# Moving the TensorE mean-of-squares matmuls for the FFN norm and the KV norm behind the first projection group of each stage

A Trainium2 kernel in raw Bass, reviewed for correctness before it was run.

## The reference

~~~python
import jax, jax.numpy as jnp
from jax import lax
import numpy as np
D_MODEL = 1024
BATCH = 1
SEQ = 256
DEPTH = 2
DEC_BATCH = 8
DEC_SEQ = 4
PAST_LEN = 2048
PAGE_SIZE = 128
N_A_LAYERS = DEPTH // 2
N_B_LAYERS = DEPTH - N_A_LAYERS
N_DENSE = (DEPTH + 1) // 2
N_MOE = DEPTH // 2
CONV_CH = D_MODEL
CONV_W = 31
HEAD_DIM = 64
N_HEADS = D_MODEL // HEAD_DIM
N_KV_HEADS = 4
GROUP = N_HEADS // N_KV_HEADS
WINDOW = 128
BLOCK = WINDOW
NUM_BUCKETS = 32
MAX_DISTANCE = 128
D_FF = 2816
N_EXPERTS = 8
TOP_K = 2
D_FF_EXPERT = 3584
EPS = 1e-6
kernel_name = 'yoco_conformer_swa_sink_moe_step'
def rms_norm(x, g):
    xf = x.astype(jnp.float32)
    y = xf * lax.rsqrt(jnp.mean(xf * xf, axis=-1, keepdims=True) + EPS)
    return (y * g.astype(jnp.float32)).astype(x.dtype)
def layer_norm(x, g, b):
    xf = x.astype(jnp.float32)
    mu = jnp.mean(xf, axis=-1, keepdims=True)
    xc = xf - mu
    var = jnp.mean(xc * xc, axis=-1, keepdims=True)
    y = xc * lax.rsqrt(var + EPS) * g.astype(jnp.float32) + b.astype(jnp.float32)
    return y.astype(x.dtype)
def t5_bucket(dist):
    n = np.maximum(dist, 0)
    max_exact = NUM_BUCKETS // 2
    large = max_exact + (np.log(np.maximum(n, 1) / max_exact) / np.log(MAX_DISTANCE / max_exact)
                         * (NUM_BUCKETS - max_exact)).astype(np.int32)
    large = np.minimum(large, NUM_BUCKETS - 1)
    return np.where(n < max_exact, n, large).astype(np.int32)
def rel_bias_heads(rel_bias, dist):
    q_len, s_len = dist.shape
    b = jnp.take(rel_bias, jnp.asarray(t5_bucket(dist)), axis=0).astype(jnp.float32)
    return jnp.transpose(b, (2, 0, 1)).reshape(N_KV_HEADS, GROUP, q_len, s_len)
def sink_attend(s, sinks, v, eq):
    sink = sinks.astype(jnp.float32).reshape(N_KV_HEADS, GROUP)[:, :, None, None]
    m = jnp.maximum(jnp.max(s, axis=-1, keepdims=True), sink)
    p = jnp.exp(s - m)
    denom = jnp.sum(p, axis=-1, keepdims=True) + jnp.exp(sink - m)
    return jnp.einsum(eq, (p / denom).astype(v.dtype), v)
def swa_prompt(q, k, v, sinks, rel_bias):
    B, T = q.shape[0], q.shape[1]
    nb = T // BLOCK
    qb = q.reshape(B, nb, BLOCK, N_KV_HEADS, GROUP, HEAD_DIM)
    def band(t):
        tb = t.reshape(B, nb, BLOCK, N_KV_HEADS, HEAD_DIM)
        prev = jnp.pad(tb, ((0, 0), (1, 0), (0, 0), (0, 0), (0, 0)))[:, :-1]
        return jnp.concatenate([prev, tb], axis=2)
    kb, vb = band(k), band(v)
    s = jnp.einsum('bnqkgd,bnskd->bnkgqs', qb, kb).astype(jnp.float32) * (HEAD_DIM ** -0.5)
    dist = np.arange(BLOCK)[:, None] + BLOCK - np.arange(2 * BLOCK)[None, :]
    valid = (dist >= 0) & (dist < WINDOW)
    first = (np.arange(nb)[:, None, None] == 0) & (np.arange(2 * BLOCK)[None, None, :] < BLOCK)
    valid = valid[None] & ~first
    s = s + rel_bias_heads(rel_bias, dist)
    s = jnp.where(valid[None, :, None, None], s, -jnp.inf)
    o = sink_attend(s, sinks, vb, 'bnkgqs,bnskd->bnqkgd')
    return o.reshape(B, T, N_HEADS * HEAD_DIM)
def swa_sample(q, kc, vc, sinks, rel_bias):
    Bd, S = q.shape[0], q.shape[1]
    s = jnp.einsum('bqkgd,bskd->bkgqs', q, kc).astype(jnp.float32) * (HEAD_DIM ** -0.5)
    dist = np.arange(S)[:, None] + WINDOW - np.arange(WINDOW + S)[None, :]
    valid = (dist >= 0) & (dist < WINDOW)
    s = s + rel_bias_heads(rel_bias, dist)
    s = jnp.where(valid, s, -jnp.inf)
    o = sink_attend(s, sinks, vc, 'bkgqs,bskd->bqkgd')
    return o.reshape(Bd, S, N_HEADS * HEAD_DIM)
def conv_module(x, prev, g_norm, w_pw1, b_pw1, w_dw, b_dw, g_ln, b_ln, w_pw2, b_pw2):
    h = rms_norm(x, g_norm)
    u = h @ w_pw1 + b_pw1
    a, gt = jnp.split(u, 2, axis=-1)
    u = a * jax.nn.sigmoid(gt)
    full = jnp.concatenate([prev, u], axis=1)
    c = lax.conv_general_dilated(full, w_dw[:, None, :], window_strides=(1,), padding='VALID',
                                 dimension_numbers=('NWC', 'WIO', 'NWC'),
                                 feature_group_count=CONV_CH) + b_dw
    c = jax.nn.silu(layer_norm(c, g_ln, b_ln))
    return x + c @ w_pw2 + b_pw2, full[:, -(CONV_W - 1):]
def dense_swiglu(x, g, w_gate, w_up, w_down):
    h = rms_norm(x, g)
    return x + (jax.nn.silu(h @ w_gate) * (h @ w_up)) @ w_down
def moe_swiglu(x, g, w_router, w_eg, w_eu, w_ed):
    h = rms_norm(x, g)
    hf = h.reshape(-1, D_MODEL)
    logits = (hf @ w_router).astype(jnp.float32)
    top_v, top_i = lax.top_k(logits, TOP_K)
    gates = jax.nn.softmax(top_v, axis=-1)
    combine = jnp.einsum('tk,tke->te', gates,
                         jax.nn.one_hot(top_i, N_EXPERTS, dtype=jnp.float32)).astype(h.dtype)
    y = jnp.zeros_like(hf)
    for e in range(N_EXPERTS):
        he = jax.nn.silu(hf @ w_eg[e]) * (hf @ w_eu[e])
        y = y + combine[:, e:e + 1] * (he @ w_ed[e])
    return x + y.reshape(x.shape)
def trunk(x, conv_prev, k_win, v_win, P):
    N, T = x.shape[0], x.shape[1]
    h = x
    conv_out = []
    k = v = kc = vc = None
    for l in range(DEPTH):
        if l < N_A_LAYERS:
            prev = (jnp.zeros((N, CONV_W - 1, CONV_CH), x.dtype) if conv_prev is None else conv_prev[l])
            h, st = conv_module(h, prev, P['g_conv_norm'][l], P['w_pw1'][l], P['b_pw1'][l],
                                P['w_dw'][l], P['b_dw'][l], P['g_ln'][l], P['b_ln'][l],
                                P['w_pw2'][l], P['b_pw2'][l])
            conv_out.append(st)
        else:
            j = l - N_A_LAYERS
            if j == 0:
                hk = rms_norm(h, P['g_kv_norm'])
                kv = (hk @ P['w_kv']).reshape(N, T, 2, N_KV_HEADS, HEAD_DIM)
                k = rms_norm(kv[:, :, 0], P['g_k_norm'])
                v = kv[:, :, 1]
                if k_win is not None:
                    kc = jnp.concatenate([k_win, k], axis=1)
                    vc = jnp.concatenate([v_win, v], axis=1)
            hq = rms_norm(h, P['g_attn_norm'][j])
            q = rms_norm((hq @ P['w_q'][j]).reshape(N, T, N_KV_HEADS, GROUP, HEAD_DIM), P['g_q_norm'][j])
            if k_win is None:
                o = swa_prompt(q, k, v, P['sinks'][j], P['rel_bias'])
            else:
                o = swa_sample(q, kc, vc, P['sinks'][j], P['rel_bias'])
            h = h + o @ P['w_o'][j]
        if l % 2 == 0:
            i = l // 2
            h = dense_swiglu(h, P['g_ffn_norm'][i], P['w_gate'][i], P['w_up'][i], P['w_down'][i])
        else:
            i = l // 2
            h = moe_swiglu(h, P['g_moe_norm'][i], P['w_router'][i], P['w_e_gate'][i],
                           P['w_e_up'][i], P['w_e_down'][i])
    if k_win is None:
        k_new, v_new = k[:, -WINDOW:], v[:, -WINDOW:]
    else:
        k_new, v_new = kc[:, -WINDOW:], vc[:, -WINDOW:]
    return h, jnp.stack(conv_out), k_new, v_new
def setup_inputs(seed: int = 0) -> dict:
    key = jax.random.key(seed)
    ks = iter(jax.random.split(key, 40))
    def nrm(shape, scale):
        return jax.random.normal(next(ks), shape, jnp.float32) * scale
    def gain(shape):
        return 1.0 + nrm(shape, 0.02)
    HD = N_HEADS * HEAD_DIM
    return {
        'x_prompt': nrm((BATCH, SEQ, D_MODEL), 1.0),
        'x_sample': nrm((DEC_BATCH, DEC_SEQ, D_MODEL), 1.0),
        'state_conv': nrm((N_A_LAYERS, DEC_BATCH, CONV_W - 1, CONV_CH), 0.5),
        'cache_k_win': nrm((DEC_BATCH, WINDOW, N_KV_HEADS, HEAD_DIM), 1.0),
        'cache_v_win': nrm((DEC_BATCH, WINDOW, N_KV_HEADS, HEAD_DIM), 1.0),
        'g_conv_norm': gain((N_A_LAYERS, D_MODEL)),
        'w_pw1': nrm((N_A_LAYERS, D_MODEL, 2 * CONV_CH), D_MODEL ** -0.5),
        'b_pw1': nrm((N_A_LAYERS, 2 * CONV_CH), 0.02),
        'w_dw': nrm((N_A_LAYERS, CONV_W, CONV_CH), CONV_W ** -0.5),
        'b_dw': nrm((N_A_LAYERS, CONV_CH), 0.02),
        'g_ln': gain((N_A_LAYERS, CONV_CH)),
        'b_ln': nrm((N_A_LAYERS, CONV_CH), 0.02),
        'w_pw2': nrm((N_A_LAYERS, CONV_CH, D_MODEL), CONV_CH ** -0.5),
        'b_pw2': nrm((N_A_LAYERS, D_MODEL), 0.02),
        'g_kv_norm': gain((D_MODEL,)),
        'w_kv': nrm((D_MODEL, 2 * N_KV_HEADS * HEAD_DIM), D_MODEL ** -0.5),
        'g_k_norm': gain((HEAD_DIM,)),
        'g_attn_norm': gain((N_B_LAYERS, D_MODEL)),
        'w_q': nrm((N_B_LAYERS, D_MODEL, HD), D_MODEL ** -0.5),
        'g_q_norm': gain((N_B_LAYERS, HEAD_DIM)),
        'sinks': nrm((N_B_LAYERS, N_HEADS), 1.0),
        'w_o': nrm((N_B_LAYERS, HD, D_MODEL), HD ** -0.5),
        'rel_bias': nrm((NUM_BUCKETS, N_HEADS), 0.5),
        'g_ffn_norm': gain((N_DENSE, D_MODEL)),
        'w_gate': nrm((N_DENSE, D_MODEL, D_FF), D_MODEL ** -0.5),
        'w_up': nrm((N_DENSE, D_MODEL, D_FF), D_MODEL ** -0.5),
        'w_down': nrm((N_DENSE, D_FF, D_MODEL), D_FF ** -0.5),
        'g_moe_norm': gain((N_MOE, D_MODEL)),
        'w_router': nrm((N_MOE, D_MODEL, N_EXPERTS), D_MODEL ** -0.5),
        'w_e_gate': nrm((N_MOE, N_EXPERTS, D_MODEL, D_FF_EXPERT), D_MODEL ** -0.5),
        'w_e_up': nrm((N_MOE, N_EXPERTS, D_MODEL, D_FF_EXPERT), D_MODEL ** -0.5),
        'w_e_down': nrm((N_MOE, N_EXPERTS, D_FF_EXPERT, D_MODEL), D_FF_EXPERT ** -0.5),
    }
def reference(x_prompt, x_sample, state_conv, cache_k_win, cache_v_win,
              g_conv_norm, w_pw1, b_pw1, w_dw, b_dw, g_ln, b_ln, w_pw2, b_pw2,
              g_kv_norm, w_kv, g_k_norm,
              g_attn_norm, w_q, g_q_norm, sinks, w_o, rel_bias,
              g_ffn_norm, w_gate, w_up, w_down,
              g_moe_norm, w_router, w_e_gate, w_e_up, w_e_down):
    P = dict(g_conv_norm=g_conv_norm, w_pw1=w_pw1, b_pw1=b_pw1, w_dw=w_dw, b_dw=b_dw,
             g_ln=g_ln, b_ln=b_ln, w_pw2=w_pw2, b_pw2=b_pw2,
             g_kv_norm=g_kv_norm, w_kv=w_kv, g_k_norm=g_k_norm,
             g_attn_norm=g_attn_norm, w_q=w_q, g_q_norm=g_q_norm, sinks=sinks, w_o=w_o,
             rel_bias=rel_bias,
             g_ffn_norm=g_ffn_norm, w_gate=w_gate, w_up=w_up, w_down=w_down,
             g_moe_norm=g_moe_norm, w_router=w_router, w_e_gate=w_e_gate,
             w_e_up=w_e_up, w_e_down=w_e_down)
    y_prompt, conv_p, k_p, v_p = trunk(x_prompt, None, None, None, P)
    y_sample, conv_s, k_s, v_s = trunk(x_sample, state_conv, cache_k_win, cache_v_win, P)
    return (y_prompt, y_sample, conv_p, conv_s, k_p, k_s, v_p, v_s)
_drawn_inputs = setup_inputs
def setup_inputs(seed=0):
    import zlib
    import numpy as np
    out = dict(_drawn_inputs(seed))
    spreads = {}
    factors = {'g_kv_norm': 8.09,
     'g_attn_norm': 27.073,
     'g_q_norm': 35.761,
     'sinks': 18.446,
     'g_ffn_norm': 3.633,
     'b_ln': 2.754,
     'g_moe_norm': 8.0}
    for name, (base, spread) in spreads.items():
        noise = np.random.default_rng([zlib.crc32(name.encode()), seed]).standard_normal(out[name].shape)
        drawn = base * np.exp(spread * noise) if base else spread * noise
        out[name] = __import__('jax').numpy.asarray(drawn.astype(out[name].dtype))
    for name, factor in factors.items():
        out[name] = (out[name] * factor).astype(out[name].dtype)
    return out
~~~

## The kernel before

This version passed the check below.

Parts that the change does not touch are left out, as marked.

~~~python
from contextlib import ExitStack
import numpy as np
import concourse.bass as bass
from concourse import mybir
F32 = mybir.dt.float32
F32R = mybir.dt.float32r
I32 = mybir.dt.int32
ALU = mybir.AluOpType
ACT = mybir.ActivationFunctionType
AX = mybir.AxisListType
P = 128
D = 1024
KT_D = D // P
SEQ, NB, DS = 256, 8, 4
NS = NB * DS
T = SEQ + NS
TT = [(0, 128), (128, 128), (256, NS)]
CW = 31
HD, NH, NKV, GR = 64, 16, 4, 4
WIN = 128
FF, FE, NE, TOP_K = 2816, 3584, 8, 2
FT = FF // P
FH = FT // 2
EPS = 1e-6
MASKED = -1e30
UNIT = 2048
BPU = UNIT // P
CH = 256
NCH = FE // CH
UPE = 3 * NCH
LAND, RING = 6, 4
RAW = 4
SLOTS = 128
PASSES = -(-T // SLOTS)
PLACE_AT = 4
GATHER_AT = 11
SUMS_AT = 5
PICKS_AT = 9
NOT_HERE = 4096.0
DVE_CHANNELS = [0, 2, 4, 6]
PE_CHANNELS = [1, 3, 5, 7]
CONV_BEHIND = {3: 0, 5: 1, 7: 2}
TAPS_BEHIND = [9, 3, 3, 33, 3, 33, 3]
TAPS = 8
FILL = 5
GROUPS = [range(a, min(a + TAPS, CW)) for a in range(0, CW, TAPS)]
DOWN_UNITS = -(-KT_D * FH // BPU)
U_PW1 = 0
U_PW2 = U_PW1 + KT_D
U_GU = [U_PW2 + KT_D // 2, 0]
U_DOWN = [U_GU[0] + FH, 0]
U_GU[1] = U_DOWN[0] + DOWN_UNITS
U_DOWN[1] = U_GU[1] + FH
U_K = U_DOWN[1] + DOWN_UNITS
U_V = U_K + 1
U_Q = U_V + 1
U_O = U_Q + KT_D // 2
DENSE = U_O + KT_D // 2
DOWN_LAST = KT_D * FH - BPU * (DOWN_UNITS - 1)
VEC = {}
# ... lines 61 to 66 left out
NVEC = _at
CON = {}
# ... lines 69 to 73 left out
NCON = _at
NREL = 33
RLEN = 384
def build(nc, io):
    with ExitStack() as ctx:
        def sb(name, shape, dt=F32, stack=ctx):
            return stack.enter_context(nc.sbuf_tensor(name, shape, dt))
        def sem(name):
            return ctx.enter_context(nc.semaphore(name))
        bank = [ctx.enter_context(nc.psum_tensor(f"bank{i}", [P, 512], F32)) for i in range(8)]
        STAT, MEAN = bank[7], bank[6]
# ... lines 85 to 87 left out
        X = sb("X", [P, KT_D, T])
# ... lines 89 to 122 left out
        QZ = raw_flat[:, 0:16 * 64].rearrange("p (n b r) -> p n b r", n=2, b=NB)
# ... lines 124 to 181 left out
        v_done, v_ready, in_kc, in_vc = sem("v_done"), sem("v_ready"), sem("in_kc"), sem("in_vc")
        in_bias = [sem("in_bias0"), sem("in_bias1")]
        sc_done, s_ready, nm_ready, es_arg, p_ready, pn_ready = (
            sem(n) for n in ("sc_done", "s_ready", "nm_ready", "es_arg", "p_ready", "pn_ready"))
        pT_done, pT_ready, pv_done, o_hi_ready, o_ready = (
            sem(n) for n in ("pT_done", "pT_ready", "pv_done", "o_hi_ready", "o_ready"))
        kq_copied = sem("kq_copied")
        qz_zero, kq_scaled, rt_done, rt_ready = (sem(n) for n in ("qz_zero", "kq_scaled", "rt_done", "rt_ready"))
        qz_ready, kc_ready, in_bias_s = sem("qz_ready"), sem("kc_ready"), sem("in_bias_s")
        wo_done, x_attn = sem("wo_done"), sem("x_attn")
        hm_ready, lg_done, lg_ready, htok_done, htok_ready, ex_ready, sel_ready, pos_done, route_ready = (
            sem(n) for n in ("hm_ready", "lg_done", "lg_ready", "htok_done", "htok_ready", "ex_ready",
                             "sel_ready", "pos_done", "route_ready"))
        h_stored, rt_inverse, htok_scaled, rows_placed, rows_ready, gates_ready, xt_ready, oe_hi_ready, zero_made, pick_zero, zero_stored, rows_seen, gate_kept = (
            sem(n) for n in ("h_stored", "rt_inverse", "htok_scaled", "rows_placed", "rows_ready", "gates_ready",
                             "xt_ready", "oe_hi_ready", "zero_made", "pick_zero",
                             "zero_stored", "rows_seen", "gate_kept"))
        P_ready, gathered, xe_hi_ready, xe_ready, PT_done, PT_ready = (
            sem(n) for n in ("P_ready", "gathered", "xe_hi_ready", "xe_ready", "PT_done", "PT_ready"))
        esilu_ready, he_ready, heT_done, heT_hi_ready, heT_ready = (
            sem(n) for n in ("esilu_ready", "he_ready", "heT_done", "heT_hi_ready", "heT_ready"))
        oe_ready, oe_lo_ready, y_done, y_added, y_placed, y_free, y_loaded, back_ready = (
            sem(n) for n in ("oe_ready", "oe_lo_ready", "y_done", "y_added", "y_placed", "y_free", "y_loaded", "back_ready"))
        stored, conv_stored, kv_stored = sem("stored"), sem("conv_stored"), sem("kv_stored")
        STEPS = [(0, 0), (0, 1), (1, 0), (1, 1), None, (2, 0), (2, 1), (3, 0), (3, 1)]
        TURNS = [0]
        for _step in STEPS:
            TURNS.append(TURNS[-1] + (2 if _step is None else _step[1] + 1))
        owner = [i for i in range(len(STEPS)) for _ in range(TURNS[i + 1] - TURNS[i])]
        OUT_STEPS = [i for i, _step in enumerate(STEPS) if _step is None or _step[0] % 2 == 1]
        FIRST_UNITS = [(0, 0), (0, 1), (1, 0), (1, 1)]
        def sample_out(rows, ng, i):
            return bank[6][rows, 256 * ng:256 * ng + 256].rearrange("p (b i g t) -> p i g b t", b=NB, i=2, g=GR)[:, i]
        def sample_rows(dst, rows, ng):
            return dst[rows, GR * ng:GR * ng + GR, SEQ:T].rearrange("p g (b t) -> p g b t", b=NB)
        def unit_read(n):
            if n < U_PW2:
                return used, n + 1
            if n < U_GU[0]:
                return pw2_done, 2 * (n - U_PW2) + 2
            for half in range(2):
                before = KT_D + (FH + DOWN_UNITS - 1) * half
                if n < U_DOWN[half]:
                    return used, before + n - U_GU[half] + 1
                if n < U_DOWN[half] + DOWN_UNITS - 1:
                    return used, before + FH + n - U_DOWN[half] + 1
                if n == U_DOWN[half] + DOWN_UNITS - 1:
                    return down_done, KT_D * (half + 1)
            if n == U_K:
                return kq_done, 2
            if n == U_V:
                return v_done, 1
            if n < U_O:
                return kq_done, 2 + 2 * (n - U_Q) + 2
            return wo_done, 2 * (n - U_O) + 2
        USED_BEFORE = KT_D + 2 * (FH + DOWN_UNITS - 1)
        def added(q, k):
            return (KT_D - 2) * (q - 2) + k
        def h_number(a, k):
            return KT_D * a + k if a < 3 else 3 * KT_D + 2 * k + (a - 3)
        P_HOME = [0, 1, 2, 0, None, 1, 2, 0, 1]
        def probs(s):
            w = (STEPS[s][1] + 1) * P
            if P_HOME[s] == 2:
                return P3[:, :, 0:w]
            return S[:, P_HOME[s], 0:GR * w].rearrange("p (g s) -> p g s", g=GR)
        def toeplitz(head, n_heads, rows, first, cols):
            per_head = P * RLEN
            return bass.AP(tensor=io["rel_rows"].tensor, offset=head * per_head + first,
                           ap=[[RLEN - 1, rows], [per_head, n_heads], [1, cols]])
        h_rows = nc.dram_tensor("h_rows", [T + SLOTS, D], F32, kind="Internal").ap()
        y_rows = nc.dram_tensor("y_rows", [T + SLOTS, D], F32, kind="Internal").ap()
        block = ctx.enter_context(nc.Block())
        @block.sync
        def _(sp):
            for i in range(4):
                sp.dma_start(X[:, 2 * i:2 * i + 2, :], io["x"][:, 2 * i:2 * i + 2, :]).then_inc(in_x[i], 16)
            for n in range(DENSE):
                if n >= LAND:
                    sp.wait_ge(split, n - LAND + 1)
                cols = UNIT
                if n in (U_DOWN[0] + DOWN_UNITS - 1, U_DOWN[1] + DOWN_UNITS - 1):
                    cols = DOWN_LAST * P
                sp.dma_start(land[n % LAND][:, 0:cols], io["w_dense"][n, :, 0:cols]).then_inc(landed[n % LAND], 16)
            def expert_pass(first_trip):
                with sp.Fori(0, NE) as e:
                    trip = sp.snap(first_trip + e)
                    for u in range(UPE):
                        ch, j = divmod(u, 3)
                        if u < LAND:
                            sp.wait_ge(split, DENSE - LAND + 1 + u)
                        if j < 2:
                            sp.wait_ge(split, trip * (2 * NCH) + (DENSE + 2 * (ch - 2) + j + 1))
                        else:
                            sp.wait_ge(d_split, trip * NCH + (ch + 1))
                        slot = (DENSE + u) % LAND
                        sp.dma_start(land[slot][:], io["w_expert"][bass.ds(e, 1), u, :, :].rearrange(
                            "a p n -> (a p) n")).then_inc(landed[slot], 16)
            expert_pass(0)
            sp.wait_ge(route_ready, 1)
            passes = sp.value_load(trips[0:1, 0:1], min_val=1, max_val=PASSES)
            with sp.If(passes > 1):
                with sp.Fori(1, passes) as p:
                    expert_pass(p * NE)
            for a in range(0, KT_D, 2):
                sp.wait_ge(y_added, KT_D + a + 2)
                sp.dma_start(io["y"][:, a:a + 2, :], X[:, a:a + 2, :]).then_inc(stored, 16)
            sp.wait_ge(stored, 64)
            sp.wait_ge(conv_stored, 32)
            sp.wait_ge(kv_stored, 80)
        @block.tensor
        def _(pe):
            def mm3(out, w, x, start, stop):
                pe.matmul(out, w[0], x[0], start=start, stop=False)
                pe.matmul(out, w[0], x[1], start=False, stop=False)
                return pe.matmul(out, w[1], x[0], start=False, stop=stop)
            def wblock(n, i):
                a, b = i * P, (i + 1) * P
                return w_hi[n % RING][:, a:b], w_lo[n % RING][:, a:b]
            def H(k, a=0, b=T):
                return H_hi[:, k, a:b], H_lo[:, k, a:b]
            def G(k):
                return G_hi[:, k, :], G_lo[:, k, :]
            def wait_h(a, k):
                m = h_number(a, k)
                pe.wait_ge(h_ready[m % 2], m // 2 + 1)
            def mean_part(q, k):
                if q == 0:
                    pe.wait_ge(sq_first[k % 2], k // 2 + 1)
                else:
                    pe.wait_ge(sq_ready, KT_D * (q - 1) + k + 1)
                pe.matmul(STAT[:, 0:T], c("mean_d"), sq[:, k % 2, :], start=(k == 0),
                          stop=(k == KT_D - 1)).then_inc(sq_summed, 1)
            def mean_of_sum(q):
                pe.wait_ge(sq_added, added(q, KT_D - 2))
                pe.matmul(STAT[:, 0:T], c("mean_d"), sq_sum[:], start=True, stop=False)
                pe.wait_ge(sq_ready, KT_D * q)
                pe.matmul(STAT[:, 0:T], c("mean_d"), sq[:, 1, :], start=False, stop=True).then_inc(sq_summed, 1)
            def keep_busy(out, n):
                for _ in range(n):
                    pe.matmul(out[:, 0:256], ident, con[:, 0:256], start=True, stop=True)
            pe.wait_ge(up_zero, 1)
            for _ in range(5):
                pe.matmul(bank[5][0:30, 0:240], Up[:, 0, 0:30], Up[:, :, 0:30],
                          start=True, stop=True)
            pe.wait_ge(in_con, 16)
            for k in range(KT_D):
                mean_part(0, k)
            keep_busy(bank[5], 12)
            def conv(m):
                if m == 0:
                    pe.wait_ge(rb_ready, 1)
                if m >= 2:
                    pe.wait_ge(cp_ready, m - 1)
                pe.wait_ge(u_ready, PE_CHANNELS[m] + 1)
                for g, taps in enumerate(GROUPS):
                    pe.wait_ge(diag_ready, CW * m + taps[-1] + 1)
                    for w in taps:
                        last = pe.matmul(bank[4 + m % 2][:, 0:SEQ], diag[:, g, w - taps[0], :],
                                         Up[:, PE_CHANNELS[m], w:w + SEQ], start=(w == 0), stop=(w == CW - 1))
                    last.then_inc(diag_used, 1)
            for j in range(KT_D):
                pe.wait_ge(split, U_PW1 + j + 1)
                if j >= 2:
                    pe.wait_ge(u_ready, j - 1)
                for half in range(2):
                    out = bank[2 * (j % 2) + half][:, 0:T]
                    for k in range(KT_D):
                        if j == 0 and half == 0:
                            wait_h(0, k)
                        last = mm3(out, wblock(U_PW1 + j, KT_D * half + k), H(k), k == 0, k == KT_D - 1)
                last.then_inc(used, 1)
                if j == 0:
                    pe.wait_ge(in_rel, 32)
                    pe.matmul(bank[5][0:NH, 0:RLEN], relb[:, :], buckets[:, :], start=True, stop=True).then_inc(rel_sum, 1)
                if j in CONV_BEHIND:
                    conv(CONV_BEHIND[j])
            conv(3)
            pe.wait_ge(cs_ready, KT_D)
            by_end = [0, 2, 1, 3, 4, 5, 6, 7]
            for k in by_end:
                if k in DVE_CHANNELS:
                    pe.wait_ge(c_ready, DVE_CHANNELS.index(k) + 1)
                else:
                    pe.wait_ge(cp_ready, PE_CHANNELS.index(k) + 1)
                last = pe.matmul(MEAN[:, 0:T], c("mean_d"), C[:, k, :], start=(k == by_end[0]), stop=(k == by_end[-1]))
            last.then_inc(mean_ready, 1)
            for k in range(KT_D):
                mean_part(1, k)
            keep_busy(bank[5], 9)
            for d in range(KT_D):
                n = U_PW2 + d // 2
                pe.wait_ge(split, n + 1)
                if d >= 4:
                    pe.wait_ge(x_conv, d - 3)
                for k in range(KT_D):
                    if d == 0:
                        wait_h(1, k)
                    last = mm3(bank[d % 4][:, 0:T], wblock(n, KT_D * (d % 2) + k), H(k), k == 0, k == KT_D - 1)
                last.then_inc(pw2_done, 1)
            mean_of_sum(2)
            for half in range(2):
                for i in range(FH):
                    f = FH * half + i
                    n = U_GU[half] + i
                    pe.wait_ge(split, n + 1)
                    if f >= 2:
                        pe.wait_ge(a_raw, f - 1)
                    for part in range(2):
                        out = bank[2 * (f % 2) + part][:, 0:T]
                        for k in range(KT_D):
                            if f == 0 and part == 0:
                                wait_h(2, k)
                            last = mm3(out, wblock(n, KT_D * part + k), G(k), k == 0, k == KT_D - 1)
                    last.then_inc(used, 1)
                for d in range(KT_D):
                    if KT_D * half + d >= 2:
                        pe.wait_ge(x_ffn, KT_D * half + d - 1)
                    for i in range(FH):
                        f = FH * half + i
                        unit, blk = divmod(FH * d + i, BPU)
                        n = U_DOWN[half] + unit
                        pe.wait_ge(split, n + 1)
                        pe.wait_ge(a_ready, f + 1)
                        a = f % (FH + 1)
                        last = mm3(bank[4 + d % 2][:, 0:T], wblock(n, blk), (A_hi[:, a, :], A_lo[:, a, :]),
                                   i == 0, i == FH - 1)
                        if blk == BPU - 1 and i < FH - 1:
                            last.then_inc(used, 1)
                    last.then_inc(down_done, 1)
            mean_of_sum(3)
            pe.wait_ge(split, U_K + 1)
            for t in range(2):
                for k in range(KT_D):
                    if t == 0:
                        wait_h(3, k)
                    last = mm3(bank[t][:, 0:T], wblock(U_K, KT_D * t + k), H(k), k == 0, k == KT_D - 1)
                last.then_inc(kq_done, 1)
            def head_mean(i):
                pe.wait_ge(kq_sq, i + 1)
                if i >= 2:
                    pe.wait_ge(kq_sd, i - 1)
                pe.matmul(bank[4 + i % 2][:, 0:T], c("mean_head"), sq[:, i % 2, :], start=True,
                          stop=True).then_inc(kq_ms, 1)
            pe.wait_ge(split, U_V + 1)
            for i, (t0, nt) in enumerate(TT):
                for k in range(KT_D):
                    a = k * 256
                    last = mm3(bank[2 + i // 2][0:nt, 256 * (i % 2):256 * (i % 2) + 256],
                               H(k, t0, t0 + nt), (w_hi[U_V % RING][:, a:a + 256], w_lo[U_V % RING][:, a:a + 256]),
                               k == 0, k == KT_D - 1)
                if i < 2:
                    head_mean(i)
            last.then_inc(v_done, 1)
            pe.wait_ge(rr_ready, 4)
            for i, (t0, nt) in enumerate(TT):
                last = pe.matmul(bank[6][0:nt, i:i + 1], rr[:, t0:t0 + nt], c("mean_head")[:, 0:1], start=True, stop=True)
            last.then_inc(rt_done, 1)
            for t in range(KT_D):
                n = U_Q + t // 2
                pe.wait_ge(split, n + 1)
                pe.wait_ge(kq_copied, t + 1 if t < 2 else max(2, t - 1))
                if t == 2:
                    pe.wait_ge(v_ready, 1)
                for k in range(KT_D):
                    if t == 0:
                        wait_h(4, k)
                    last = mm3(bank[t % 4][:, 0:T], wblock(n, KT_D * (t % 2) + k), G(k),
                               k == 0, k == KT_D - 1)
                last.then_inc(kq_done, 1)
                if t >= 1:
                    head_mean(2 + t - 1)
            head_mean(2 + KT_D - 1)
            def scores(s):
                if s >= 2:
                    pe.wait_ge(s_ready, s - 1)
                if s == 4:
                    pe.wait_ge(kq_ready, 2 + KT_D)
                if STEPS[s] is None:
                    pe.wait_ge(qz_ready, 1)
                    for b in range(NB):
                        pair, half = divmod(b, 2)
                        at = (WIN + NS) * (pair % 2)
                        out = bank[2 * (s % 2) + pair // 2][64 * half:64 * half + 64, :]
                        for ng in range(2):
                            pe.matmul(out[:, at:at + WIN], QZ[:, ng, b, :], KC[:, ng, b, 0:WIN],
                                      start=(ng == 0), stop=(ng == 1))
                        for ng in range(2):
                            last = pe.matmul(out[:, at + WIN:at + WIN + NS], QZ[:, ng, b, :], K[:, ng, SEQ:T],
                                             start=(ng == 0), stop=(ng == 1))
                    last.then_inc(sc_done, 1)
                    return
                n, b = STEPS[s]
                ng, i = divmod(n, 2)
                rows = slice(HD * i, HD * i + HD)
                for g in range(GR):
                    q = Q[rows, GR * ng + g, P * b:P * b + P]
                    if b == 0:
                        last = pe.matmul(bank[2 * (s % 2)][:, P * g:P * g + P], q, K[rows, ng, 0:P],
                                         start=True, stop=True)
                    else:
                        last = pe.matmul(bank[2 * (s % 2) + g // 2][:, 2 * P * (g % 2):2 * P * (g % 2) + 2 * P],
                                         q, K[rows, ng, 0:2 * P], start=True, stop=True)
                last.then_inc(sc_done, 1)
            def turn_probs(s):
                if s == 0:
                    pe.wait_ge(kq_sd, 2 + KT_D)
                    for _ in range(FILL):
                        pe.matmul(bank[4][:, 0:256], ident, con[:, 0:256], start=True, stop=True)
                pe.wait_ge(pn_ready, s + 1)
                for m in range(TURNS[s], TURNS[s + 1]):
                    kb = m - TURNS[s]
                    if m >= 2:
                        pe.wait_ge(pT_ready, m - 1)
                    for g in range(GR):
                        out = bank[4 + m % 2][:, P * g:P * g + P]
                        if STEPS[s] is None:
                            src = SS[:, g, 0:WIN] if kb == 0 else SS[:, g, WIN:WIN + NS]
                            last = pe.transpose(out if kb == 0 else out[0:NS, :], src, ident)
                        else:
                            last = pe.transpose(out, probs(s)[:, g, P * kb:P * kb + P], ident)
                    last.then_inc(pT_done, 1)
            def attend(s):
                if STEPS[s] is None:
                    pe.wait_ge(o_ready, OUT_STEPS.index(s))
                    pe.wait_ge(in_vc, 16)
                    pe.wait_ge(pT_ready, TURNS[s + 1])
                    for ng in range(2):
                        out = bank[6][:, 256 * ng:256 * ng + 256]
                        pe.matmul(out, V[0:NS, 2, P * ng:P * ng + P],
                                  pTn.rearrange("p (b n r) -> p b n r", b=NB, n=2)[:, :, ng, :], start=True, stop=False)
                        for b in range(NB):
                            a = 64 * b + 32 * ng
                            last = pe.matmul(out[:, 32 * b:32 * b + 32], VC[:, b, P * ng:P * ng + P],
                                             pTc[:, a:a + 32], start=False, stop=(b == NB - 1))
                    last.then_inc(pv_done, 1)
                    return
                n, b = STEPS[s]
                i = n % 2
                if n == 2:
                    pe.wait_ge(o_ready, 3 if b == 0 else 2)
                for kb in range(b + 1):
                    m = TURNS[s] + kb
                    pe.wait_ge(pT_ready, m + 1)
                    last = pe.matmul(bank[6 + b][HD * i:HD * i + HD, :], V[:, kb, HD * n:HD * n + HD],
                                     pT[:, m % 2, :], start=(kb == 0), stop=(kb == b))
                last.then_inc(pv_done, 1)
            pe.wait_ge(kq_copied, 2 + KT_D)
            pe.wait_ge(kq_ready, 2 + GR)
            scores(0)
            scores(1)
            for s in range(len(STEPS)):
                if s + 2 < len(STEPS):
                    scores(s + 2)
                if s >= 1:
                    attend(s - 1)
                turn_probs(s)
            attend(len(STEPS) - 1)
            def squares_of(src):
                for i, (t0, nt) in enumerate(TT):
                    pe.matmul(STAT[0:nt, i:i + 1], src[:, t0:t0 + nt], c("mean_d")[:, 0:1], start=False, stop=False)
            def route_sums(k):
                pe.wait_ge(hm_ready, k + 1)
                if k == 0:
                    pe.wait_ge(pick_zero, 1)
                    pe.matmul(STAT[:, 0:32], ident, pick[:, 0, 0:32], start=True, stop=False)
                if k == KT_D - 1:
                    pe.wait_ge(sq_added, added(4, KT_D - 2))
                    squares_of(sq_sum)
                    pe.wait_ge(sq_ready, KT_D * 4)
                    squares_of(sq[:, 1, :])
                for i, (t0, nt) in enumerate(TT):
                    last = pe.matmul(STAT[0:nt, 8 + NE * i:8 + NE * i + NE], Hm[:, k, t0:t0 + nt], router[:, k, :],
                                     start=False, stop=False)
                if k == KT_D - 1:
                    pe.matmul(STAT[:, 0:32], ident, pick[:, 0, 0:32], start=False, stop=True).then_inc(lg_done, 1)
            def to_tokens(k):
                if k >= 4:
                    pe.wait_ge(htok_ready, 3)
                for i, (t0, nt) in enumerate(TT):
                    last = pe.transpose(bank[4 + i][0:nt, P * (k % 4):P * (k % 4) + P], Hm[:, k, t0:t0 + nt], ident)
                if k % 4 == 3:
                    last.then_inc(htok_done, 1)
            pe.wait_ge(o_ready, len(OUT_STEPS))
            for d in range(KT_D):
                n = U_O + d // 2
                pe.wait_ge(split, n + 1)
                if d >= 4:
                    pe.wait_ge(x_attn, d - 3)
                for k in range(KT_D):
                    last = mm3(bank[d % 4][:, 0:T], wblock(n, KT_D * (d % 2) + k), H(k), k == 0, k == KT_D - 1)
                last.then_inc(wo_done, 1)
                if d >= 2:
                    route_sums(d - 2)
                    to_tokens(d - 2)
            pe.wait_ge(kv_stored, 80)
            pe.sem_inc(d_used, 2)
            for k in (KT_D - 2, KT_D - 1):
                route_sums(k)
            for k in (KT_D - 2, KT_D - 1):
                to_tokens(k)
            sel = lg[:, 1]
            pe.wait_ge(sel_ready, 1)
            for i, (t0, nt) in enumerate(TT):
                for j in range(i + 1):
                    m = TT[j][1]
                    pe.matmul(STAT[0:nt, 32 + NE * i:32 + NE * i + NE], (c("before") if j == i else c("ones"))[0:m, 0:nt],
                              sel[0:m, j, :], start=(j == 0), stop=(j == i))
            for j in range(3):
                m = TT[j][1]
                last = pe.matmul(STAT[:, 64:64 + NE], c("ones")[0:m, :], sel[0:m, j, :], start=(j == 0), stop=(j == 2))
            last.then_inc(pos_done, 1)
            def gather(trip, h):
                pe.wait_ge(xt_ready, 16 * (trip + 1))
                for k in range(4):
                    last = pe.transpose(bank[4 + h][:, P * k:P * k + P], xt[:, (4 * h + k) * P:(4 * h + k + 1) * P], ident)
                last.then_inc(gathered, 1)
            def slot_rows(out):
                for j, (t0, nt) in enumerate(TT):
                    last = pe.matmul(out[:, 0:2], pick[0:nt, j, :], tok[0:nt, j, :],
                                     start=(j == 0), stop=(j == 2))
                last.then_inc(rows_placed, 1)
            def turn_picks():
                for j, (t0, nt) in enumerate(TT):
                    last = pe.transpose(bank[4][:, t0:t0 + nt], pick[0:nt, j, :], ident[0:nt, 0:nt])
                last.then_inc(PT_done, 1)
            pe.wait_ge(P_ready, 1)
            slot_rows(bank[0])
            pe.wait_ge(htok_ready, 6)
            keep_busy(bank[1], 6)
            gather(0, 0)
            gather(0, 1)
            pe.wait_ge(route_ready, 1)
            n_trips = pe.value_load(trips[0:1, 1:2], min_val=NE, max_val=PASSES * NE)
            def sums_back(k):
                if k == 0:
                    pe.wait_ge(y_loaded, 48)
                if k >= 2:
                    pe.wait_ge(y_added, k - 1)
# ... lines 621 to 648 left out
            with pe.Fori(0, n_trips) as trip:
# ... lines 650 to 654 left out
                def down(ch):
# ... lines 656 to 659 left out
                    for h in range(2):
                        for k in range(2):
                            a = D * k + 512 * h
                            last = mm3(bank[2 + h][:, :], (heT_hi[:, P * k:P * k + P], heT_lo[:, P * k:P * k + P]),
                                       (d_hi[ch % 2][:, a:a + 512], d_lo[ch % 2][:, a:a + 512]),
                                       ch == 0 and k == 0, ch == NCH - 1 and k == 1)
                    last.then_inc(d_used, 1)
                for ch in range(NCH):
# ... lines 668 to 699 left out
        def _(act):
# ... lines 701 to 713 left out
            def square(q, src, k):
                if q == 1:
                    act.wait_ge(sq_summed, KT_D * q + k - 1)
                elif k >= 3:
                    act.wait_ge(sq_added, added(q, k - 2))
                dst = sq_sum[:] if q >= 2 and k == 0 else sq[:, k % 2, :]
                act.activation(dst, src[:, k, :], ACT.Square).then_inc(sq_ready, 1)
            def root(q):
# ... lines 722 to 780 left out
            for k in range(KT_D):
                act.wait_ge(x_conv, k + 1)
                square(2, X, k)
                h_hi(2, k, G_hi)
                if k % 2 and k < KT_D - 1:
                    hi_to(U_PW2 + RING + k // 2 + 1)
            root(2)
# ... lines 788 to 854 left out
            def exps(s):
                sm = small[:, s % 2, :]
                act.wait_ge(nm_ready, s + 1)
                for g in range(GR):
                    if STEPS[s] is None:
                        part = SS[:, g, :]
                    else:
                        part = probs(s)[:, g, :]
                    act.activation(part, part, ACT.Exp, bias=sm[:, 4 + g:5 + g], accum_out=sm[:, 8 + g:9 + g])
                act.wait_ge(es_arg, s + 1)
                act.activation(sm[:, 16:20], sm[:, 12:16], ACT.Exp).then_inc(p_ready, 1)
# ... lines 866 to 933 left out
            for k in range(KT_D):
                act.wait_ge(x_attn, k + 1)
                square(4, X, k)
                if k % 2 and k < KT_D - 1:
                    expert_hi(0, *FIRST_UNITS[k // 2])
                if k == 5:
# ... lines 940 to 1006 left out
        def _(dve):
# ... lines 1008 to 1050 left out
            for k in range(KT_D):
# ... lines 1052 to 1056 left out
                if k == 1:
                    lo_to(1)
                if k % 2 and k >= 3:
                    h_lo_odd(0, k - 2, H_hi, H_lo)
            h_lo_odd(0, KT_D - 1, H_hi, H_lo)
# ... lines 1062 to 1132 left out
            for d in range(KT_D):
# ... lines 1134 to 1137 left out
                gained(2, "g_ffn", d)
                if d % 2 and d >= 3:
                    h_lo_odd(2, d - 2, G_hi, G_lo)
                if d % 2 and d < KT_D - 1:
                    lo_to(U_PW2 + RING + d // 2 + 1)
                if 1 <= d <= KT_D - 2:
# ... lines 1144 to 1244 left out
            def normalise(s):
# ... lines 1246 to 1249 left out
                for g in range(GR):
                    if STEPS[s] is None:
                        part = SS[:, g, :]
                    else:
                        part = probs(s)[:, g, :]
                    last = dve.tensor_scalar(part, part, sm[:, 20 + g:21 + g], None, ALU.mult)
                last.then_inc(pn_ready, 1)
            def o_lo(s):
# ... lines 1258 to 1296 left out
            for d in range(KT_D):
# ... lines 1298 to 1300 left out
                dve.tensor_scalar(Hm[:, d, :], X[:, d, :], v("g_moe", d), None, ALU.mult).then_inc(hm_ready, 1)
                if d % 2 and d < KT_D - 1:
                    expert_lo(0, *FIRST_UNITS[d // 2])
                if 1 <= d <= KT_D - 2:
                    add_square(4, d)
            LG, SEL, EX, DIFF, TMP, COMB = (lg[:, i] for i in range(6))
# ... lines 1307 to 1529 left out
def _constants():
    con = np.zeros((P, NCON), np.float32)
    def put(name, a):
        lo, hi = CON[name]
        con[:, lo:hi] = a
    part = np.arange(P)
    put("ident", np.eye(P))
    put("mean_d", 1.0 / D)
    put("mean_head", (part[:, None] // HD == part[None, :] // HD) / HD)
    put("ones", 1.0)
    put("before", part[:, None] < part[None, :])
    put("iota", np.arange(SLOTS)[None, :])
    pair, seq_of_col = np.arange(4)[None, :, None], (np.arange(NS) // DS)[None, None, :]
    own = (2 * pair + (part // 64)[:, None, None]) == seq_of_col
    put("own_new", np.where(own, 0.0, MASKED).reshape(P, 4 * NS))
    put("tie", (np.arange(NE)[None, :] < np.arange(NE)[:, None]).reshape(1, -1))
# ... lines 1546 to 1555 left out
def _layout(i):
# ... lines 1557 to 1560 left out
    parts = {
# ... lines 1562 to 1564 left out
        "g_moe": ch(f["g_moe_norm"]), "g_k": np.tile(f["g_k_norm"], 2)[:, None],
        "g_q": np.tile(f["g_q_norm"][0], 2)[:, None],
        "sink_row": np.tile(np.repeat(f["sinks"][0], DS), 2)[:, None],
        "sinks": np.tile(f["sinks"][0][None, :], (P, 1)),
# ... lines 1569 to 1608 left out
OUTS = {"y": [P, KT_D, T], "conv_p": [P, KT_D, CW - 1], "conv_s": [P, KT_D, NB, DS + CW - 1],
        "k_p": [P, 2, WIN], "k_s": [P, 2, NB, WIN + DS], "v_p": [WIN, 256], "v_s": [NB, WIN, 256]}
def kernel(**inputs):
# ... lines 1612 to 1615 left out
    io = {n[3:]: nc.dram_tensor(n, list(a.shape), F32, kind="ExternalInput").ap() for n, a in arrays.items()}
    for n, shape in OUTS.items():
        io[n] = nc.dram_tensor(f"out_{n}", shape, F32, kind="ExternalOutput").ap()
    io["rel_rows"] = nc.dram_tensor("rel_rows", [NH * P * RLEN], F32, kind="Internal").ap()
# ... lines 1620 to 1630 left out
~~~

## The change

The RMS factors of the FFN and KV norms are applied after the projections, so TensorE does not need the mean of squares before it starts multiplying. The change issues `mean_of_sum(2)` after the first gate group and `mean_of_sum(3)` after the first K group. TensorE can then start on channel 0 as soon as `wait_h` allows, instead of idling until the squares of all eight channels are summed. The statistic is still issued early enough for `root` to finish before its result is needed.

~~~diff
--- before.py
+++ after.py
@@ -378,9 +378,8 @@
                     if d == 0:
                         wait_h(1, k)
                     last = mm3(bank[d % 4][:, 0:T], wblock(n, KT_D * (d % 2) + k), H(k), k == 0, k == KT_D - 1)
                 last.then_inc(pw2_done, 1)
-            mean_of_sum(2)
             for half in range(2):
                 for i in range(FH):
                     f = FH * half + i
                     n = U_GU[half] + i
@@ -392,8 +391,10 @@
                         for k in range(KT_D):
                             if f == 0 and part == 0:
                                 wait_h(2, k)
                             last = mm3(out, wblock(n, KT_D * part + k), G(k), k == 0, k == KT_D - 1)
+                        if f == 0 and part == 0:
+                            mean_of_sum(2)
                     last.then_inc(used, 1)
                 for d in range(KT_D):
                     if KT_D * half + d >= 2:
                         pe.wait_ge(x_ffn, KT_D * half + d - 1)
@@ -408,16 +409,17 @@
                                    i == 0, i == FH - 1)
                         if blk == BPU - 1 and i < FH - 1:
                             last.then_inc(used, 1)
                     last.then_inc(down_done, 1)
-            mean_of_sum(3)
             pe.wait_ge(split, U_K + 1)
             for t in range(2):
                 for k in range(KT_D):
                     if t == 0:
                         wait_h(3, k)
                     last = mm3(bank[t][:, 0:T], wblock(U_K, KT_D * t + k), H(k), k == 0, k == KT_D - 1)
                 last.then_inc(kq_done, 1)
+                if t == 0:
+                    mean_of_sum(3)
             def head_mean(i):
                 pe.wait_ge(kq_sq, i + 1)
                 if i >= 2:
                     pe.wait_ge(kq_sd, i - 1)
~~~

## The check

The check is the build for the chip, then a run in the instruction-level simulator with its race detector on. The run must end, and the outputs must be finite and agree with the reference within bounds. The ways it can end:

A. it passes
B. a data race: two accesses to the same memory (SBUF, PSUM or DRAM) that nothing orders, a PSUM bank conflict among them
C. a semaphore race: a wait that different increments can meet, or an increment or clear that is not ordered with a wait and can change what the wait sees
D. deadlock or hang: instructions wait on each other for ever, whether the build finds the cycle, the simulator stops, or the run times out
E. NaN or inf turns up in an output or on the way
F. wrong values: finite, but they differ from the reference by more than the check allows
G. a read of memory that was never written or still holds another tile's data, or an access out of bounds
H. the build refuses the kernel: no space, an operand or instruction that the hardware rules do not allow, or a check of the builder such as low-precision accumulation
I. the chip stops the program with an error

## The review, before the run

**What the moved call used to order.** `mean_of_sum(2)` waits for `sq_added` ≥ 6 and `sq_ready` ≥ 16. ScalarE issues square k only after `act.wait_ge(x_conv, k + 1)`. Reaching `sq_ready` 16 therefore implied `x_conv` = 8, so every pw2 output had been read out of PSUM. Standing before the gate loop, the call also acted as the barrier that freed banks 0–3. The review has to ask what replaces it.

**FFN start, bank 0 (least trusted).**
- pw2 writes `bank[d % 4][:, 0:T]`, so bank 0 holds d = 0 and then d = 4.
- The reuse guard is `if d >= 4: pe.wait_ge(x_conv, d - 3)`. Its last value, at d = 7, is 4, which proves only that d = 0..3 were read.
- The reader of d = 4 signals with the fifth `x_conv`.
- The next TensorE work is f = 0, part 0, with `out = bank[2 * (f % 2) + part]`, which is bank 0 again. Its first matmul has `start=True`.

The remaining waits before that matmul are these:
- `split` ≥ U_GU[0] + 1 = 13. The hi and lo halves of unit 12 come from `hi_to(U_PW2 + RING + k // 2 + 1)` and `lo_to(...)` at k = d = 1, which is 13. This implies about `x_conv` ≥ 2.
- `if f >= 2: pe.wait_ge(a_raw, f - 1)` does not apply at f = 0.
- `wait_h(2, 0)` has m = 16, so it needs `h_ready[0]` ≥ 9. That is channel 0 only, and implies `x_conv` ≥ 1.

None of these reaches 5. `wait_h(2, 3)` would imply the d = 5 step through `h_lo_odd`, but by then the matmuls of k = 0 have already overwritten bank 0. TensorE's write and the residual add's read of bank 0 for d = 4 have no order between them. Three pw2 groups of TensorE time usually separate them, but no semaphore does. The Trainium skill's PSUM page says the hardware does not arbitrate such a pair on one bank and quadrant. A `pe.wait_ge(x_conv, 5)` would be needed.

Part 1 writes bank 1 after `mean_of_sum(2)`, so it is covered. f = 1 on banks 2 and 3 is covered too.

**KV start.** K at t = 0 writes bank 0, last used by f = 20. The down loop of half 1 waits `a_ready` up to 22 before this point, so the bank has been drained. t = 1 on bank 1 follows the same argument. Down outputs sit in banks 4 and 5. `head_mean`, which rewrites those banks, still follows `mean_of_sum(3)`.

**sq and sq_sum.**
- `square(3, X, 0)` rewrites `sq_sum` after the down outputs, which follow `mean_of_sum(2)` in TensorE order. This is safe.
- Head squares reuse `sq[:, i % 2, :]`. Slot 1 needs the second K tile, which is issued after `mean_of_sum(3)`.
- Slot 0 needs the first K tile, whose `kq_done` ≥ 1 now comes before `mean_of_sum(3)`, so that call no longer shows there that the last `add_square(3, 6)` has read slot 0. If `root(3)` precedes the head squares on ScalarE, its wait on `sq_summed` closes this. Those lines are not shown, so this is a second, smaller doubt.

**Counts.** `sq_summed` still reaches 16, 17 and 18 in the same order. `last` in the gate loop is the part 1 matmul, so `used` is unchanged. `kq_done` is attached before `mean_of_sum(3)`, one increment per tile.

**Deadlock.** `h_hi(2, k, G_hi)` precedes `root(2)` on ScalarE. The h values needed by the first group come from loops that do not need the mean. No cycle is visible.

**PSUM groups.** The statistic uses bank 7 with its own start and stop, between closed groups. The arithmetic is unchanged, so values and finiteness should hold.

Chances: A 0.15, B 0.77, C 0.02, D 0.03, E 0.005, F 0.015, G 0.005, H 0.005, I 0.00.

Forecast: B.

## The result

The version failed with a data race.

~~~text
PsumBankConflict: PSUM bank conflict (core 0): PE WRITE(bank0) and the earlier DVE READ(bank0) both use PSUM bank 0, partitions 0-31, and nothing orders them: the earlier instruction is DVE instruction #236 and engine PE is only synchronized with DVE instructions through #231. Two engines may not access one 2048-byte PSUM bank within the same 32-partition quadrant at the same time, reads included and whether or not their bytes overlap (here partitions 0-127 on DVE and 0-127 on PE): the bank is one single-ported RAM per partition and the hardware does not arbitrate. On trn2 the NEFF runs to completion and NRT reports TRAINIUM_NC_ERROR_TYPE_PSUM_COLLISION (NRT_EXEC_COMPLETED_WITH_ERR, code 1004), a colliding read can return corrupted data and a colliding Activation or DVE write is mostly dropped; measured for every pairing of a PE write, an Activation read or write and a DVE read or write in one block, clean across quadrants and across banks. Order the two with a semaphore wait, or put them on different banks. (neuron-cc's scheduler fences such pairs, in a pass concourse does not run; Tile serializes the accesses to each PSUM bank.)
Prior Instruction I-7288 : DVE TensorScalarPtr wait:S[pw2_done]>=5 out=[dt.float32@X_set+1152:[[2304, 128], [1, 288]]] in=[dt.float32@bank0_set:[[512, 128], [1, 288]], dt.float32@vec_set+52:[[171, 128], [1, 1]], dt.float32@X_set+1152:[[2304, 128], [1, 288]]] op0=AluOpType.add reverse0=False op1=AluOpType.add reverse1=False apply_transpose=False is_tensor_scalar_addr=False is_scalar_tensor_tensor=True is_tensor_tensor_scan=False negate_second_output=False  update:S[x_conv]++1
Current Instruction I-1752 :  PE Matmult wait:S[h_ready_even]>=9 out=[dt.float32@bank0_set:[[512, 128], [1, 288]]] in=[dt.float32r@G_hi_3_set:[[2304, 128], [1, 288]], dt.float32r@w_hi0_set:[[2048, 128], [1, 128]]] start_tensor_calc=True stop_tensor_calc=False tile_size=(128, 128) tile_position=(0, 0) 
~~~

## The repair

A later version passed the same check. Against the failing version:

~~~diff
--- before.py
+++ after.py
@@ -382,18 +382,20 @@
             for half in range(2):
                 for i in range(FH):
                     f = FH * half + i
                     n = U_GU[half] + i
                     pe.wait_ge(split, n + 1)
                     if f >= 2:
                         pe.wait_ge(a_raw, f - 1)
                     for part in range(2):
                         out = bank[2 * (f % 2) + part][:, 0:T]
+                        if f < 2:
+                            pe.wait_ge(x_conv, KT_D // 2 + 2 * f + part + 1)
                         for k in range(KT_D):
                             if f == 0 and part == 0:
                                 wait_h(2, k)
                             last = mm3(out, wblock(n, KT_D * part + k), G(k), k == 0, k == KT_D - 1)
                         if f == 0 and part == 0:
                             mean_of_sum(2)
                     last.then_inc(used, 1)
                 for d in range(KT_D):
                     if KT_D * half + d >= 2:
~~~

## Why

**The lines.** The pw2 loop writes `bank[d % 4][:, 0:T]`, so bank 0 holds d = 0 and then d = 4. Its only reuse guard is `if d >= 4: pe.wait_ge(x_conv, d - 3)`. The largest value that asks for is 4, at d = 7, and it proves that the outputs of d = 0 to 3 were read. Nothing in this loop waits for the readers of d = 4 to 7.

Those readers were covered by the next statement, `mean_of_sum(2)`, through its waits. It waits for `sq_ready` ≥ KT_D * 2 = 16, and the sixteenth square is ScalarE's `square(2, X, k)` at k = 7. That square stands after `act.wait_ge(x_conv, k + 1)`, which is 8 there. A statistic call was thus also the barrier that freed banks 0 to 3 for the gate and up projections.

The change moves the call behind the first matmul group of f = 0. That group writes `bank[2 * (f % 2) + part]`, which is bank 0. TensorE now reaches it after `x_conv` ≥ 4, `split` ≥ 13 and `wait_h(2, 0)`. The guard `if f >= 2: pe.wait_ge(a_raw, f - 1)` does not apply at f = 0.

**The message.** The current instruction waits `S[h_ready_even]>=9`. By `h_number(2, 0)` = 16 this is the wait for channel 0, and it stands on the first matmul of f = 0, part 0. It starts a group in bank 0 with weights from `w_hi0`, the ring slot of unit 12.

The prior instruction waits `S[pw2_done]>=5`, reads `bank0` and writes `X_set+1152`. 1152 is 4 × 288, so this is the residual add of d = 4. It carries `update:S[x_conv]++1`, the fifth increment. The checker finds TensorE ordered with VectorE only through #231, and this reader is #236. No wait before the matmul reaches it.

**The repair.** It adds `pe.wait_ge(x_conv, KT_D // 2 + 2 * f + part + 1)` for f < 2. The values are 5, 6, 7 and 8 for banks 0, 1, 2 and 3, exactly the last pw2 reader of each bank. The first one, `x_conv` ≥ 5 before f = 0 part 0, removes the reported conflict. The increment sits on the reading instruction itself, so this is a true order between read and overwrite; it does not merely quiet the checker.

The other three values are already implied. `mean_of_sum(2)` still runs before part 1 of f = 0 and carries `x_conv` = 8 with it. They state each bank's guard where it is used, but the shown evidence does not make them necessary. No run of a repair with only the first wait is shown.

**The other half of the change.** The move of `mean_of_sum(3)` behind the first K tile has nothing to do with the fault. The repair leaves it in place, and the repaired version passed. K tile 0 also writes bank 0, but by then the down loop has waited `a_ready` up to 22, which follows the last gate and up outputs.

**Not settled.** The message does not show how far apart in time the two accesses were. Which VectorE step #231 belongs to cannot be counted, since parts of that loop are left out. What the change gains in time with the new wait is not shown either.

## On a chip

It could do harm: the Trainium skill's PSUM page says that a TensorE write and a VectorE read of one bank and quadrant at the same time are not arbitrated, raise an error and can give the reader wrong data. A VectorE add that came later still would read partial gate sums in place of the pw2 output; this follows from the code. Three more pw2 groups stand on TensorE between the group of d = 4 and the overwrite, so whether the two accesses would meet in a given run is not shown.

## The review in hindsight

The review forecast B and named the pair that the tool reported. The deciding step was to ask what the moved call had ordered besides its own statistic: "the call also acted as the barrier that freed banks 0–3."

It then counted the guard at its last trip, "at d = 7, is 4", and compared that with the fifth `x_conv` increment that the reader of d = 4 gives. It went through the remaining waits and found none that reaches 5. The proposed `pe.wait_ge(x_conv, 5)` is the first value of the repair, and the remark that banks 1 to 3 are covered by the call's new place agrees with the code.

Its smaller doubt, about slot 0 of `sq` around `mean_of_sum(3)`, hung on lines that are left out and was marked so. The repaired version keeps that move and passed. No real flaw shows.

## What to carry to other kernels

When a wait, or a call that contains one, is moved later, list everything its semaphores implied transitively, not only the data that the call consumes. For each PSUM bank rewritten in the gap, find the last reader on each engine and count whether a wait that still stands ahead of the write reaches that reader's increment. A guard such as `d - 3` inside a loop frees banks for later trips of that loop; its last trips can leave readers outstanding, and the next user of those banks needs a wait that covers them.
